# A change to a kernel

A Trainium2 kernel in Tile. Each change is traced through the code before it is run; then its result is given, and at the end why.

## The inputs

From the reference program:

~~~python
D_MODEL = 1024
BATCH = 1
SEQ = 512
DEPTH = 2
GRID_W = 64
CTX_LEN = 256
EPS = 1e-6
NEG_INF = -1e30
MIX_WIDTH = D_MODEL
A_GROUPS = 4
A_CHUNK = 128
A_WIDTH = MIX_WIDTH // 2
A_GDIM = A_WIDTH // A_GROUPS
B_HEADS = 8
B_WIDTH = MIX_WIDTH - A_WIDTH
B_HDIM = B_WIDTH // B_HEADS
NA_ROWS = 8
NA_COLS = 16
NA_QCB = NA_COLS
NA_KCB = 2 * NA_COLS
C_HEADS = 16
C_KV_HEADS = 4
C_HDIM = D_MODEL // C_HEADS
C_QBLOCK = 128
ROPE_THETA = 10000.0
D_FF = 2816
CONV_W = 3
N_EVEN = (DEPTH + 1) // 2
N_ODD = DEPTH // 2
IN_AB = 2 * A_WIDTH + 3 * B_WIDTH
IN_C = (C_HEADS + 2 * C_KV_HEADS) * C_HDIM
HEAD_DIM = 64
MLA_HEADS = 6
MLA_NOPE = 64
MLA_ROPE = 32
MLA_V = 64
MLA_QK = MLA_NOPE + MLA_ROPE
Q_LORA = 256
KV_LORA = 128
SWA_HEADS = 6
SWA_KV_HEADS = 2
SWA_GROUP = SWA_HEADS // SWA_KV_HEADS
WINDOW = 128
SB_HEADS = 4
BLOCK = 128
NUM_BUCKETS = 32
MAX_DISTANCE = 128
MLA_WIDTH = MLA_HEADS * MLA_V
SWA_WIDTH = SWA_HEADS * HEAD_DIM
SB_WIDTH = SB_HEADS * HEAD_DIM
def setup_inputs(seed=0):
    out = dict(first_inputs(seed))
    for name, value in second_inputs(seed + 1).items():
        if name != "x":
            out[name + "_2"] = value
    return out
def setup_inputs(seed=0):
    import zlib
    import numpy as np
    out = dict(_drawn_inputs(seed))
    spreads = {}
    factors = {'a_b_s': 2.946,
     'a_v_g': 5.291,
     'b_rpb': 5.953,
     'c_q_g': 8.0,
     'c_k_g': 8.0,
     'conv_b': 5.393,
     'q_a_norm_2': 8.0,
     'mla_q_norm_2': 8.0,
     'mla_k_norm_2': 8.0,
     'swa_q_norm_2': 7.894,
     'swa_k_norm_2': 8.0,
     'sinks_2': 200.0,
     'rel_bias_2': 2.862}
    for name, (base, spread) in spreads.items():
        noise = np.random.default_rng([zlib.crc32(name.encode()), seed]).standard_normal(out[name].shape)
        drawn = base * np.exp(spread * noise) if base else spread * noise
        out[name] = __import__('jax').numpy.asarray(drawn.astype(out[name].dtype))
    for name, factor in factors.items():
        out[name] = (out[name] * factor).astype(out[name].dtype)
    return out
~~~

## The kernel

This version passes the check below. Parts that the changes do not touch are left out, as marked.

~~~python
import heapq
from contextlib import ExitStack
import numpy as np
import concourse.bass as bass
import concourse.tile as tile
from concourse import mybir
from concourse._compat import with_exitstack
F32 = mybir.dt.float32
F32R = mybir.dt.float32r
I32 = mybir.dt.int32
AF = mybir.ActivationFunctionType
ALU = mybir.AluOpType
# ... lines 13 to 63 left out
def _consts():
# ... lines 65 to 75 left out
    inv = (np.float32(10000.0) ** (-np.arange(16, dtype=np.float32) / np.float32(16))).astype(np.float32)
# ... lines 77 to 85 left out
def weave(main, fill, r=1.0):
    acc = 0.0
    live = True
    for d in main:
        acc += r * d
        while live and acc > 0.0:
            c = next(fill, None)
            live = c is not None
            acc -= c or 0.0
    for _ in fill:
        pass
def chain(*gens):
    for g in gens:
        yield from g
def alternate(*gens):
    live = list(gens)
    while live:
        live = [g for g in live if next(g, live) is not live]
def staged(items, cost=0.5):
    depth = max(len(i) for i in items)
    for s in range(len(items) + depth - 1):
        for i in range(s, s - depth, -1):
            if 0 <= i < len(items) and s - i < len(items[i]):
                items[i][s - i]()
        yield cost
LAG = {
    ("tensor", "tensor"): 0.0, ("tensor", "vector"): 200.0, ("tensor", "scalar"): 200.0, ("vector", "tensor"): 205.0,
    ("vector", "vector"): 128.0, ("vector", "scalar"): 130.0, ("scalar", "tensor"): 230.0, ("scalar", "vector"): 142.0,
    ("scalar", "scalar"): 145.0,
}
TABLES = {"Exp": "e", "Tanh": "et", "Silu": "st", "Sigmoid": "gt", "Sin": "s"}
class _Tile:
    __slots__ = ("tag", "shape", "dtype", "name", "real", "writes", "reads", "ops", "left", "alloc", "slot", "end", "flat")
    def __init__(self, tag, shape, dtype, name, flat=False):
        self.tag, self.shape, self.dtype, self.name, self.flat = tag, shape, dtype, name, flat
        self.real = None
        self.writes, self.reads, self.ops = [], [], []
        self.alloc, self.slot, self.end = False, None, 0.0
class _View:
    __slots__ = ("t", "ap", "steps")
    def __init__(self, t, ap, steps=()):
        self.t, self.ap, self.steps = t, ap, steps
    def _to(self, f):
        return _View(self.t, f(self.ap), self.steps + (f,))
    def __getitem__(self, k):
        return self._to(lambda a: a[k])
    def rearrange(self, s, **kw):
        return self._to(lambda a: a.rearrange(s, **kw))
    def bitcast(self, d):
        return self._to(lambda a: a.bitcast(d))
    def unsqueeze(self, i):
        return self._to(lambda a: a.unsqueeze(i))
    def to_broadcast(self, s):
        return self._to(lambda a: a.to_broadcast(s))
    @property
    def shape(self):
        return self.ap.shape
    @property
    def dtype(self):
        return self.ap.dtype
    def real(self):
        a = self.t.real
        for f in self.steps:
            a = f(a)
        return a
    def box(self):
        if self.t.flat:
            return 0, 1, 0, 1 << 40
        w = 1
        for n in self.t.shape[1:]:
            w *= n
        p0, c0 = divmod(self.ap.offset, w)
        dims = self.ap.ap
        lo = hi = c0
        for s, n in dims[1:]:
            if s < 0:
                lo += s * (n - 1)
            else:
                hi += s * (n - 1)
        return p0, p0 + (dims[0][1] if dims[0][0] else 1), lo, hi + 1
    def free(self):
        n = 1
        for _, c in self.ap.ap[1:]:
# ... lines 169 to 175 stand in the diff
    def __getattr__(self, name):
        return lambda *a, **k: self.s.add(self.eng, name, a, k)
class _Program:
    ENG = ("tensor", "vector", "scalar", "sync", "gpsimd")
    def __init__(self, tc):
        self.tc = tc
        self.ops = []
# ... lines 183 to 188 stand in the diff
        for e in self.ENG:
            setattr(self, e, _Engine(self, e))
    def tag(self, tag, cap, space=None):
        self.caps[tag] = cap
        self.spaces[tag] = space
    def tile(self, tag, shape, dtype, name):
        if tag not in self.caps:
            self.tag(tag, 1)
        key = tuple(shape), dtype
        if key not in self.shapes:
            self.shapes[key] = self.scratch.dram_tensor(f"v{len(self.shapes)}", list(shape), dtype).ap()
# ... lines 200 to 210 stand in the diff
            outs.append(ins.pop())
# ... lines 212 to 218 stand in the diff
                continue
            t = v.t
            if self.spaces[t.tag] == "psum":
                psum = True
                b = (0, 128, 0, 1 << 40)
# ... lines 224 to 234 stand in the diff
        inside = lambda x: p0 <= x[1] and x[2] <= p1 and c0 <= x[3] and x[4] <= c1
        for x in t.writes:
            if x[0] is not o and hit(x) and not (w and t.flat):
                o.pre[x[0].i] = x[0]
        if w:
            for x in t.reads:
                if x[0] is not o and hit(x):
                    o.pre[x[0].i] = x[0]
            if not t.flat:
                t.writes = [x for x in t.writes if not inside(x)]
            t.reads = [x for x in t.reads if not inside(x)]
# ... lines 246 to 283 stand in the diff
    def tails(self):
        tail = [0.0] * len(self.ops)
        for o in reversed(self.ops):
            dma = o.eng in ("sync", "gpsimd")
            tail[o.i] = o.cost + (o.lag + 1200.0 if dma else 0.0) + max(
                (tail[q.i] + self.lag(o.eng, q.eng) for q in o.post), default=0.0)
        return tail
    def order(self, prio=None, window=6000):
        ops = self.ops
        N = len(ops)
        for o in ops:
            o.n, o.ready, o.prio = len(o.pre), 0.0, o.i if prio is None else prio[o.i]
        live = {t: np.zeros(N + 2, np.int32) for t in self.caps}
        slots = {t: [(0.0, i) for i in range(n)] for t, n in self.caps.items()}
        for t in self.made:
            t.alloc, t.end = False, 0.0
            if t.ops:
                t.left = [o.i for o in t.ops]
                live[t.tag][t.left[0]:t.left[-1] + 1] += 1
        for t, a in live.items():
            assert a.max() <= self.caps[t], (t, int(a.max()), int(a.argmax()))
        done = bytearray(N + 1)
        free = {e: 0.0 for e in self.ENG}
        pend = {e: [] for e in self.ENG}
        avail = {e: [] for e in self.ENG}
        parked = {t: [] for t in self.caps}
        far = []
        first = 0
        dma = 0.0
        table = None
        push, pop = heapq.heappush, heapq.heappop
        def enter(o):
            if o.i > first + window:
                push(far, o.i)
            else:
                push(pend[o.eng], (o.ready, o.prio, o.i))
        for o in ops:
            if o.n == 0:
                enter(o)
        out = []
        while len(out) < N:
            best = None
            for e in self.ENG:
                if avail[e]:
                    t = free[e]
                elif pend[e]:
                    t = max(free[e], pend[e][0][0])
                else:
                    continue
                if best is None or t < best[0]:
                    best = t, e
            assert best is not None, "stuck"
            t, e = best
            pe, av = pend[e], avail[e]
            while pe and pe[0][0] <= t:
                x = pop(pe)
                push(av, (x[1], x[2]))
            if not av:
                continue
            o = ops[pop(av)[1]]
            ok = True
            for x in o.tiles:
                if x.alloc:
                    continue
                a = x.left[0]
                if a > first and live[x.tag][first:a].max() >= self.caps[x.tag]:
                    parked[x.tag].append(o)
                    ok = False
                    break
                s = slots[x.tag]
                if s[0][0] > t:
                    push(pe, (s[0][0], o.prio, o.i))
                    ok = False
                    break
            if not ok:
                continue
            for x in o.tiles:
                if not x.alloc:
                    x.alloc = True
                    x.slot = pop(slots[x.tag])[1]
                    a = x.left[0]
                    if a > first:
                        live[x.tag][first:a] += 1
            cost = o.cost
            if o.table is not None and (table is None or table not in o.table):
                cost += 1300.0
                table = o.table[0]
            o.start = t
            free[e] = o.end = t + cost
            if e in ("sync", "gpsimd"):
                dma = max(o.end + 1100.0, dma) + o.lag
                o.end = dma
            out.append(o)
            done[o.i] = 1
            for x in o.tiles:
                x.end = max(x.end, o.end)
                l = x.left
                if len(l) == 1:
                    l.pop()
                    live[x.tag][first:o.i + 1] -= 1
                    push(slots[x.tag], (x.end + 250.0, x.slot))
                else:
                    b = l[-1]
                    l.remove(o.i)
                    if b != o.i:
                        continue
                    live[x.tag][l[-1] + 1:b + 1] -= 1
                if parked[x.tag]:
                    for q in parked[x.tag]:
                        push(avail[q.eng], (q.prio, q.i))
                    parked[x.tag] = []
            for q in o.post:
                q.ready = max(q.ready, o.end + self.lag(e, q.eng))
                q.n -= 1
                if q.n == 0:
                    enter(q)
            if o.i == first:
                while done[first]:
                    first += 1
                while far and far[0] <= first + window:
                    q = ops[pop(far)]
                    push(pend[q.eng], (q.ready, q.prio, q.i))
                for tg in parked:
                    for q in parked[tg]:
                        push(avail[q.eng], (q.prio, q.i))
                    parked[tg] = []
        self.out = out
        return max(o.end for o in out)
    def schedule(self):
        for o in self.ops:
            for p in o.pre.values():
                p.post.append(o)
        return self.order()
    def emit(self, ctx):
        tc = self.tc
        sb = ctx.enter_context(tc.tile_pool(name="sb", bufs=1))
        ps = ctx.enter_context(tc.tile_pool(name="ps", bufs=1, space=PSUM))
        dr = ctx.enter_context(tc.tile_pool(name="dr", bufs=1, space=bass.MemoryType.DRAM))
        pool = {None: sb, "psum": ps, "dram": dr}
        real = lambda v: v.real() if isinstance(v, _View) else v
        ctx.enter_context(tc.manual_schedule())
        for o in sorted(self.out, key=lambda o: (o.start, o.i)):
# ... lines 426 to 432 stand in the diff
        self.specs = []
        self.st = {}
        self.hl = {}
        self.nl = 0
        self.ns = 0
        self.i = 0
    def add(self, key, ap, n, cols=256, g=False):
        self.specs.append((key, ap, n, cols, g))
    def load_to(self, i):
        while self.nl < min(i, len(self.specs)):
            _, ap, n, _, _ = self.specs[self.nl]
            t = self.s.tc.tile("ws", [P, 2048], F32, "ws")
            self.s.nc.sync.dma_start(t[:, :n], ap)
            self.st[self.nl] = t
            self.nl += 1
    def phases(self, i):
        self.load_to(i + 1)
        assert i == self.ns
        self.ns += 1
        nc = self.s.nc
        _, _, n, cols, gen = self.specs[i]
        t = self.st.pop(i)
        if gen:
            return self.phases_g(i, t, n, cols)
        hi = self.s.tc.tile("wh", [P, 2048], F32R, "wh")
        lo = self.s.tc.tile("wl", [P, 2048], F32R, "wl")
        v = lambda a: a[:, :n].rearrange("p (k c) -> p k c", c=cols)
        w = cols // 2
        self.hl[i] = [[v(x)[:, k] for k in range(n // cols)] for x in (hi, lo)]
        def h(j):
            sl = slice(j * w, (j + 1) * w)
            nc.scalar.activation(v(hi)[:, :, sl], v(t)[:, :, sl], AF.Copy)
        def l(j):
            sl = slice(j * w, (j + 1) * w)
            nc.vector.tensor_tensor(v(lo)[:, :, sl], v(t)[:, :, sl], v(hi)[:, :, sl].bitcast(F32), ALU.subtract)
        def last():
            l(1)
            self.load_to(i + 3)
        return [lambda: h(0), lambda: (h(1), l(0)), last]
    def phases_g(self, i, t, n, cols):
        s = self.s
        parts = [s.hl("wg") for _ in range(n // 512)]
        m = 512 // cols
        self.hl[i] = [[parts[k // m][x][:, (k % m) * cols:(k % m + 1) * cols] for k in range(n // cols)] for x in (0, 1)]
        out = []
        for j, (h, l) in enumerate(parts):
            src = t[:, j * 512:(j + 1) * 512]
            out.append(lambda h=h, l=l, src=src: s.split(h, l, src))
        out.append(lambda: self.load_to(i + 3))
        return out
    def split_to(self, i):
        while self.ns < min(i, len(self.specs)):
            for f in self.phases(self.ns):
                f()
    def get(self, key, ahead=True):
        i = self.i
        self.i += 1
        assert self.specs[i][0] == key, (self.specs[i][0], key)
        self.split_to(i + 1)
        if ahead:
            self.load_to(i + 3)
            self.split_to(i + 2)
        return self.hl.pop(i)
    def ahead(self):
        self.split_to(self.i + 2)
    def ahead_phases(self):
        i = self.i + 1
        return self.phases(i) if i == self.ns and i < len(self.specs) else []
class _K:
    def __init__(self, tc, I, out, dbg):
        self.tc = tc
        self.nc = tc
        self.I = I
        self.out = out
        self.dbg = dbg or {}
        self.bg = []
        self.bgq = []
        self.carry = 0.0
        for t, n in (("g", NG), ("ld", NLD), ("X", 8), ("ws", 2), ("wh", 2), ("wl", 2), ("s8", 40), ("s32", 14), ("s64", 2)):
            tc.tag(t, n)
        tc.tag("b", 8, "psum")
        tc.tag("ybd", 1, "dram")
        tc.tag("t5d", 1, "dram")
        self.W = _Weights(self)
    def mm(self, name="mm"):
        return self.tc.tile("b", [P, 512], F32, name)
    def mm2(self, name="U"):
        return [self.mm(name) for _ in range(2)]
    def g(self, name, dtype=F32):
        return self.tc.tile("g", [P, 512], dtype, name)
    def ld(self, name, dtype=F32):
        return self.tc.tile("ld", [P, 512], dtype, name)
    def small(self, n, name, dtype=F32):
        w = 8 if n <= 8 else 32 if n <= 32 else 64
        return self.tc.tile(f"s{w}", [P, w], dtype, name)[:, :n]
    def const(self, shape, name):
        return self.tc.tile(name, shape, F32, name)
    def vec(self, n, a=0, w=None):
        o, ww = VEC[n]
        return self.vecs[:, o + a:o + a + (w or ww - a)]
    def row(self, n, a=0, w=None):
        o, ww = ROW[n]
        return self.rows[:, o + a:o + a + (w or ww - a)]
    def con(self, n, a=0, w=None):
        o, ww = CON[n]
        return self.cons[:, o + a:o + a + (w or ww - a)]
    def dump(self, name, ap, idx=None):
        if name in self.dbg:
            d = self.dbg[name]
            d = d if idx is None else d[idx]
            if ap.dtype != F32:
                ap = ap.bitcast(F32)
            self.nc.sync.dma_start(d, ap)
    def run_bg(self, budget):
        self.carry += budget
        while self.bg and self.carry > 0:
            while len(self.bgq) < 3 and len(self.bgq) < len(self.bg):
                f = self.bg[len(self.bgq)][0]
                self.bgq.append(f() if f else None)
            _, fn, cost = self.bg.pop(0)
            a = self.bgq.pop(0)
            fn(a) if a is not None else fn()
            self.carry -= cost
        if not self.bg:
# ... lines 557 to 565 stand in the diff
        a = self.small(n, "ra")
        b = self.small(n, "rb")
        out.append(y)
        nc.vector.tensor_scalar(a.bitcast(I32), v.bitcast(I32), 1, None, ALU.logical_shift_right)
        yield 0.1
        nc.vector.tensor_scalar(y.bitcast(I32), a.bitcast(I32), -1.0, 1597463007.0, ALU.mult, ALU.add)
        yield 0.1
        for _ in range(3):
            nc.vector.tensor_tensor(a, y, y, ALU.mult)
            yield 0.1
            nc.vector.scalar_tensor_tensor(b, a, -0.5, v, ALU.mult, ALU.mult)
            yield 0.1
            nc.vector.scalar_tensor_tensor(y, b, 1.5, y, ALU.add, ALU.mult)
            yield 0.1
    def rsqrt(self, v, n):
        out = []
        self.run(self.g_rsqrt(v, n, out))
        return out[0]
    def stat_p(self, acc):
        nt = acc.shape[-1] // P
        p = self.mm("st")
        for t in range(nt):
            self.nc.tensor.matmul(p[:, 2 * t:2 * t + 2], acc[:, t * P:(t + 1) * P], self.con("one"), start=True, stop=True)
        return p[:, :2 * nt]
    def g_stat(self, p, n, out):
        nt = p.shape[-1] // 2
        v = self.small(4, "rv")[:, :nt]
        self.nc.vector.tensor_scalar(
            v, p.rearrange("p (t u) -> p t u", u=2)[:, :, 0], 1.0 / n, EPS, ALU.mult, ALU.add)
        yield 0.1
        yield from self.g_rsqrt(v, nt, out)
    def stat_b(self, r):
        nt = r.shape[-1]
        p = self.mm("rb")
        for t in range(nt):
            self.nc.tensor.transpose(p[:, t * P:(t + 1) * P], r[:, t:t + 1].to_broadcast([P, P]), self.con("ident"))
        return p[:, :nt * P]
    def g_row(self, acc, n):
        p = self.stat_p(acc)
        yield 1.2
        out = []
        for i, _ in enumerate(self.g_stat(p, n, out)):
            if i % 6 == 5:
                yield 1.2
        rb = self.stat_b(out[0])
        yield 1.2
        row = self.g("row")[:, :acc.shape[-1]]
        self.nc.scalar.activation(row, rb, AF.Copy)
        yield 0.2
        return row
    def sq_acc(self, acc, x, first):
        nc = self.nc
        if first:
            nc.scalar.activation(acc, x, AF.Square)
        else:
            n = x.shape[-1]
            q = self.g("sq")[:, :n]
            nc.scalar.activation(q, x, AF.Square)
            nc.vector.tensor_tensor(acc, acc, q, ALU.add)
    def apply_items(self, X, rb, A, B, his, los, sl):
        nc = self.nc
        n = sl.stop - sl.start
        def item(k):
            u = []
            def a():
                u.append(self.g("u")[:, :n])
                nc.vector.scalar_tensor_tensor(u[0], X[k][:, sl], A[:, k:k + 1], rb, ALU.mult, ALU.mult)
                nc.scalar.activation(his[k][:, sl], u[0], AF.Identity, bias=B[:, k:k + 1])
            def b():
                nc.vector.scalar_tensor_tensor(
                    los[k][:, sl], u[0], B[:, k:k + 1], his[k][:, sl].bitcast(F32), ALU.add, ALU.subtract)
            return [a, b]
        return [item(k) for k in range(KT)]
    def update_items(self, X, o, rb, G, acc2, sl):
        nc = self.nc
        n = sl.stop - sl.start
        def item(k):
            q, u = [], []
            def z():
                u.append(self.g("u")[:, :n])
# ... lines 646 to 677 left out
    def boundary(self, tail, X, acc, A, B, his, los, first=None, upd=None, fill=None, early=0, rate=0.6):
# ... lines 679 to 703 left out
        def more(c):
            while fill is not None and c > 0:
                d = next(fill, None)
                if d is None:
# ... lines 708 to 719 left out
        if upd is None:
# ... lines 721 to 764 left out
        for _ in range(KT):
# ... lines 766 to 768 left out
        if fill is not None:
# ... lines 770 to 778 left out
    def mod_tasks(self, key, rows, outs, bias, blocks):
# ... lines 780 to 785 left out
        def comp(t, b):
            for i, (c, o) in enumerate(zip(rows, outs)):
                a = self.small(2, "mda")
                for j in range(2):
                    dst = t[j] if i == len(outs) - 1 else self.g("wmj")
                    nc.vector.scalar_tensor_tensor(
                        dst, t[j], 1.0, c[j], ALU.mult, ALU.mult, accum_out=a[:, j:j + 1])
# ... lines 793 to 822 left out
    def times(self, name, a, b):
        t = self.const([P, KT], name)
        if isinstance(b, float):
# ... lines 826 to 829 left out
    def g_lazy(self, gen):
# ... lines 831 to 838 left out
        while True:
            flush()
            g = next(gen, None)
            if g is None:
# ... lines 843 to 848 left out
    def g_proj_f(self, key, streams, post, step=1.2, k0=0):
        hi, lo = self.W.get(key)
        nc = hi[0].shape[1] // P
        def gen():
            for c in range(nc):
                cs = slice(c * P, (c + 1) * P)
                for si, (xh, xl, n) in enumerate(streams):
                    p = self.mm()[:, :n]
                    nk = len(xh)
                    cost = 0.0
                    for k in range(nk):
                        self.mm3(p, hi[k][:, cs], lo[k][:, cs], xh[k], xl[k], k == 0, k == nk - 1)
                        cost += 3 * n / 2400
                        if cost >= step and k < nk - 1:
                            yield cost, ()
                            cost = 0.0
                    phs = [post(c, si, p)]
                    if c == nc - 1 and si == len(streams) - 1:
                        phs.append(self.W.ahead_phases())
                    yield cost, phs
        yield from self.g_lazy(gen())
    def g_proj_t(self, key, streams, post, step=1.2):
        hi, lo = self.W.get(key)
        n = hi[0].shape[1]
        def gen():
            for si, (xh, xl, nt) in enumerate(streams):
                for t in range(nt // P):
# ... lines 876 to 878 left out
                    cost = 0.0
                    for k in range(nk):
                        self.mm3(p, xh[k][:, ts], xl[k][:, ts], hi[k], lo[k], k == 0, k == nk - 1)
                        cost += 3 * n / 2400
                        if cost >= step and k < nk - 1:
                            yield cost, ()
                            cost = 0.0
                    phs = [post(si, t, p)]
                    if t == nt // P - 1 and si == len(streams) - 1:
                        phs.append(self.W.ahead_phases())
                    yield cost, phs
# ... lines 890 to 926 left out
    def layer0(self):
# ... lines 928 to 970 left out
        def g_qk(box):
# ... lines 972 to 987 left out
            def post(c, si, p):
                ph = []
                for h in range(2):
                    if c == 0:
                        ph.append(qpost(h, si, p))
                    elif si == 0:
# ... lines 994 to 997 left out
            yield from self.g_proj_f("in0", st, post)
# ... lines 999 to 1038 left out
        def g_u(u):
            def post(c, si, p):
                us[2 * u + c, si] = self.g("u2")[:, :p.shape[-1]]
                return self.gelu2(us[2 * u + c, si], p)
            yield from self.g_proj_f("in0", st, post)
# ... lines 1044 to 1156 left out
    def g_pipe(self, n, qk, soft, norm, tp, evac, pv, ticks=None):
        stages = ((qk, 0), (tp, 2), (evac, 2), (soft, 0), (norm, 1), (pv, 3))
        for step in range(n + 3):
            for s, lag in stages:
                if s is soft:
                    for f in (ticks or {}).pop(step, ()):
                        f()
                i = step - lag
# ... lines 1165 to 1169 left out
    def g_attn0(self, pr, Q, K, Kl, Qc, Kc, Klc, vl, vc, yd, yc):
# ... lines 1171 to 1180 left out
        items = [("c", h) for h in range(2)] + [(n, h) for n in range(4) for h in range(2)]
# ... lines 1182 to 1203 left out
        def soft(i):
# ... lines 1205 to 1207 left out
            if n == "c":
# ... lines 1209 to 1211 left out
                for t in range(2):
                    ts = slice(t * 256, (t + 1) * 256)
                    nc.scalar.activation(E[:, ts], S[:, ts], AF.Exp, bias=m[:, t:t + 1], accum_out=l[:, t:t + 1])
# ... lines 1215 to 1219 left out
            nc.vector.tensor_scalar(E[:, 256:], S[:, 256:], 1.0, m[:, 0:1], ALU.mult, ALU.max, accum_out=m[:, 1:2])
# ... lines 1221 to 1223 left out
            nc.scalar.activation(E, E, AF.Exp, bias=nm, accum_out=l)
# ... lines 1225 to 1319 left out
    def heads(self, key, n, xh, xl):
        ws, ps = [], []
        def f(h):
            if h == 0:
                for _ in range(n):
                    ws.append(self.W.get(key, False))
# ... lines 1326 to 1338 left out
    def g_ffn(self, kup, kdn, xh, xl, n, post_up, post_dn, bg, first=(), ups=UPS_AHEAD, tail=0):
# ... lines 1340 to 1342 left out
        for pi, (i0, ni) in enumerate(PIECES):
            for i in ups[pi]:
                if i < len(first):
                    ps = first[i]
                else:
                    w = W.get(kup)
# ... lines 1349 to 1352 left out
                last = i == NH - 1 or (ups is UPS_PLAIN and i == ups[pi][-1])
# ... lines 1354 to 1360 left out
                for f in seq:
                    if f is not None:
# ... lines 1363 to 1374 left out
    def tail_units(self, key, n, hh, hl, k0, post):
        out = [[], []]
        for _ in range(n):
            hi, lo = self.W.get(key, False)
            for c in range(hi[0].shape[1] // P):
                cs = slice(c * P, (c + 1) * P)
                for h in range(2):
                    out[h].append(self.tail_group(hi, lo, hh, hl, cs, slice(256 * h, 256 * h + 256), k0, post))
                k0 += 1
        return out
    def tail_group(self, hi, lo, hh, hl, cs, sl, kt, post):
# ... lines 1386 to 1391 left out
        return m, lambda: [f() for f in post(kt, ps[0], sl)]
# ... lines 1393 to 1416 left out
    def layer1(self, sx, sc, tail):
        nc, I, W = self.nc, self.I, self.W
        xh, xl, _ = sx
        ch, cl, _ = sc
# ... lines 1421 to 1425 left out
        for nm in ("c_q_g", "c_k_g"):
            t = self.g("rt" + nm)
            tv = t.rearrange("p (a t f) -> p a t f", a=4, t=4)
            for a, (half, tb) in enumerate(((0, cos), (1, sin), (0, sin), (1, cos))):
                gb = self.row(nm, half * 32, 32).unsqueeze(1).to_broadcast([P, 4, 32])
                nc.vector.tensor_tensor(tv[:, a], tb, gb, ALU.mult)
            tabs.append(tv)
        def g_normrope(xs, nb, tab, outs):
            ss = self.small(16, "hss")[:, :8 * nb]
            raws = []
            hi, lo = W.get("qkv")
# ... lines 1437 to 1467 left out
            def item(j):
# ... lines 1469 to 1488 left out
                return [n, plain] if tab is None else [n, lambda: turn(0), lambda: turn(1)]
            yield from staged([item(j) for j in range(nb)], 0.4)
        V = [self.g("V") for _ in range(3)]
        def vpost(t0):
            def post(si, t, p):
                tt = t0 + t
                return [lambda: nc.scalar.activation(V[tt // 2][:, (tt % 2) * 256:(tt % 2 + 1) * 256], p, AF.Copy)]
            return post
# ... lines 1497 to 1543 left out
        items = [(pair, t, h) for pair in range(8) for t in range(4) for h in range(2)]
# ... lines 1545 to 1576 left out
        def soft(i):
# ... lines 1578 to 1586 left out
            for h in range(2):
# ... lines 1588 to 1590 left out
                nc.scalar.activation(E, st[i - 1 + h][0], AF.Exp, bias=m[:, h:h + 1], accum_out=l[:, 0:1])
                nc.scalar.activation(e, C[:, h * TC:(h + 1) * TC], AF.Exp, bias=m[:, h:h + 1], accum_out=l[:, 1:2])
# ... lines 1593 to 1833 left out
    def mixer2(self, l, tail, acc, A):
# ... lines 1835 to 1873 left out
        def g_lat():
            ss = self.small(8, "lss")
            cq = [self.g("cq") for _ in TT]
            def post(si, t, p):
                def a():
                    q = self.g("sq")
                    nc.scalar.activation(cq[t][:, :256], p, AF.Copy)
                    nc.scalar.activation(q[:, :256], p, AF.Square, accum_out=ss[:, t:t + 1])
                return [a]
            yield from self.g_proj_t(in2, sx, post)
            def post(si, t, p):
                def a():
# ... lines 1886 to 1888 left out
                    nc.scalar.activation(q[:, :128], p[:, :128], AF.Square, accum_out=ss[:, 4 + t:5 + t])
                return [a]
            yield from self.g_proj_t(in2, sx, post)
# ... lines 1892 to 1919 left out
        def g_swin():
# ... lines 1921 to 1924 left out
            for j, (c0, n) in enumerate(((0, 192), (192, 192), (384, 256))):
                def post(si, t, p, j=j, c0=c0, n=n):
# ... lines 1927 to 1939 left out
                yield from self.g_proj_t(in2, sx, post)
# ... lines 1941 to 2033 left out
        for i, nm in enumerate(("mla_q", "mla_k")):
            tv = t_[:, i * 256:(i + 1) * 256].rearrange("p (a t f) -> p a t f", a=4, t=4)
            for a, (half, tb) in enumerate(((0, cos), (1, sin), (0, sin), (1, cos))):
                gb = self.row(nm, l * 32 + half * 16, 16).unsqueeze(1).to_broadcast([P, 4, 16])
# ... lines 2038 to 2159 left out
    def g_attn_mla(self, box, need, tri, O, SC):
        nc = self.nc
        items = [(pr, t, h) for pr in range(3) for t in range(4) for h in range(2)]
# ... lines 2163 to 2171 left out
        def soft(i):
# ... lines 2173 to 2180 left out
            nc.scalar.activation(E[:, :n], E[:, :n], AF.Exp, bias=nm, scale=SC, accum_out=l)
# ... lines 2182 to 2211 left out
    def g_attn_swa(self, l, Q, K, Kl, V, O):
# ... lines 2213 to 2216 left out
        items = [(t, pr) for t in range(4) for pr in range(3)]
# ... lines 2218 to 2239 left out
        def soft(i):
# ... lines 2241 to 2255 left out
            for hh in range(2):
                cs = slice(hh * 256 + 256 - n, hh * 256 + 256)
                nc.scalar.activation(E[:, cs], E[:, cs], AF.Exp, bias=nm[:, hh:hh + 1], accum_out=ll[:, hh:hh + 1])
# ... lines 2259 to 2305 left out
        items = [(pr, t, h) for pr in range(2) for t in range(4) for h in range(2)]
# ... lines 2307 to 2354 left out
    def add(key, name, idx, cols=256, g=0):
        a = I[name]
        for n, u in enumerate(idx):
            W.add(key, a[u], a.shape[2], cols, n < g)
# ... lines 2359 to 2373 left out
        for i, (_, n) in enumerate(SB2_UNITS):
# ... lines 2375 to 2495 left out
def kernel(**inputs):
# ... lines 2497 to 2501 left out
    for n, v in d.items():
        arrays[f"in_{n}"] = v
        I[n] = nc.dram_tensor(f"in_{n}", v.shape, mybir.dt.from_np(v.dtype), kind="ExternalInput").ap()
# ... lines 2505 to 2509 left out
~~~

## The check

Each version is built for the chip and then run in the instruction-level simulator with its race detector on. The run must end, and the outputs must be finite and agree with the reference within bounds. A version can fail by a data race, a semaphore race, a deadlock, NaN or inf, wrong values, a read of memory that it has not written, or a refusal by the build. The simulator fills memory that was never written with NaN and refuses most reads of bytes that still belong to an earlier tile. Tile gives a tile its slot at its first write; tiles of one tag take their slots in the order in which the code first writes them, while other ready work may be reordered; a deadlock over slots is found when the kernel is built.

## Change 1, to the kernel above

~~~diff
--- before.py
+++ after.py
@@ -169,7 +169,7 @@
             n *= c
         return n
 class _Op:
-    __slots__ = ("i", "eng", "name", "args", "kw", "pre", "post", "tiles", "cost", "lag", "table", "prio", "n", "ready", "start", "end")
+    __slots__ = ("i", "eng", "calls", "pre", "post", "tiles", "cost", "lag", "table", "prio", "n", "ready", "start", "end")
 class _Engine:
     def __init__(self, s, eng):
         self.s, self.eng = s, eng
@@ -183,6 +183,7 @@
         self.caps = {}
         self.spaces = {}
         self.made = []
+        self.glued = self.half = None
         import concourse.bacc as bacc
         self.scratch = bacc.Bacc("TRN2", target_bir_lowering=False, num_devices=1)
         self.shapes = {}
@@ -200,11 +201,25 @@
         t = _Tile(tag, tuple(shape), dtype, name, self.spaces[tag] == "dram")
         self.made.append(t)
         return _View(t, self.shapes[key])
+    def glue(self):
+        self.glued = _Op()
+        o = self.glued
+        o.calls, o.pre, o.post, o.tiles, o.cost, o.table = [], {}, [], [], 0.0, None
+    def loose(self):
+        self.glued = None
     def add(self, eng, name, args, kw):
-        o = _Op()
-        o.i, o.eng, o.name, o.args, o.kw = len(self.ops), eng, name, args, kw
-        o.pre, o.post, o.tiles = {}, [], []
-        self.ops.append(o)
+        o = self.glued
+        half = args[0].t if name == "matmul" and args[1].free() == 64 else None
+        if half is not None and half is self.half and len(self.ops[-1].calls) < 4:
+            o = self.ops[-1]
+        self.half = half
+        if o is None or (o.calls and o.eng != eng):
+            o = _Op()
+            o.calls, o.pre, o.post, o.tiles, o.cost, o.table = [], {}, [], [], 0.0, None
+        if not o.calls:
+            o.i, o.eng = len(self.ops), eng
+            self.ops.append(o)
+        o.calls.append((name, args, kw))
         outs = [args[0]]
         ins = list(args[1:])
         if name == "tensor_tensor_reduce":
@@ -212,7 +227,6 @@
         if kw.get("accum_out") is not None:
             outs.append(kw["accum_out"])
         ins += [v for k, v in kw.items() if k != "accum_out"]
-        seen = set()
         psum = False
         for v, w in [(v, False) for v in ins] + [(v, True) for v in outs]:
             if not isinstance(v, _View):
@@ -224,11 +238,10 @@
             else:
                 b = v.box()
             self.touch(o, t, b, w)
-            if t not in seen:
-                seen.add(t)
+            if t not in o.tiles:
                 o.tiles.append(t)
                 t.ops.append(o)
-        self.price(o, psum)
+        self.price(o, name, args, kw, psum)
     def touch(self, o, t, b, w):
         p0, p1, c0, c1 = b
         hit = lambda x: x[1] < p1 and p0 < x[2] and x[3] < c1 and c0 < x[4]
@@ -246,38 +259,37 @@
             t.writes.append((o, *b))
         else:
             t.reads.append((o, *b))
-    def price(self, o, psum):
-        n = o.args[0].free() if isinstance(o.args[0], _View) else 0
-        o.table = None
+    def price(self, o, name, args, kw, psum):
+        views = [v for v in args if isinstance(v, _View)]
+        n = max(v.free() for v in views) if views else 0
         if o.eng == "tensor":
-            if o.name == "transpose":
-                o.cost = 107.0
+            a, b = args[1], args[2]
+            f = a.dtype == F32
+            if name == "transpose":
+                o.cost += 109.0
+            elif f and a.free() == 64:
+                o.cost += b.free() * 1.05
+            elif f:
+                o.cost += max(b.free() / 0.6, 160.0 if b.free() < 16 else 216.0)
             else:
-                a = o.args[1]
-                k = a.ap.ap[0][1]
-                f = o.args[2].dtype == F32
-                n = o.args[2].free()
-                o.cost = n / 2.4 * (4 if f else 1)
-                if f and a.free() == 64:
-                    o.cost /= 2
-                o.cost = max(o.cost, 213.0 if f and a.free() == 128 else 50.0)
+                o.cost += max(b.free() / 2.4, 107.0) + 2.5
         elif o.eng == "scalar":
-            n = max(n, o.args[1].free())
-            o.cost = n * 0.833 + (50 if self.spaces[o.args[1].t.tag] == "psum" else 93)
-            if o.kw.get("accum_out") is not None:
+            o.cost += n * 0.833 + (50 if self.spaces[args[1].t.tag] == "psum" else 93)
+            if kw.get("accum_out") is not None:
                 o.cost += 186
-            f = o.args[2].name if hasattr(o.args[2], "name") else str(o.args[2])
+            f = args[2].name if hasattr(args[2], "name") else str(args[2])
             o.table = TABLES.get(f)
         elif o.eng == "vector":
-            n = max([n] + [v.free() for v in o.args[1:] if isinstance(v, _View)])
-            two = o.name in ("tensor_scalar", "tensor_copy", "memset")
-            ptr = o.name in ("tensor_scalar", "scalar_tensor_tensor") and any(isinstance(v, _View) for v in o.args[2:4][:1 if o.name != "tensor_scalar" else 2])
-            o.cost = n * (0.52 if two and not psum and o.kw.get("accum_out") is None else 1.0417) + 69 + (61 if ptr else 0)
+            fast = name in ("tensor_scalar", "tensor_copy", "memset") and not psum and kw.get("accum_out") is None
+            scal = args[2:4] if name == "tensor_scalar" else args[2:3] if name == "scalar_tensor_tensor" else ()
+            o.cost += n * (0.52 if fast else 1.0417) + 69 + (61 if any(isinstance(v, _View) for v in scal) else 0)
         else:
-            a = o.args[1] if isinstance(o.args[1], _View) else o.args[0]
-            by = a.free() * a.ap.ap[0][1] * 4 if isinstance(a, _View) else 0
+            v = views[0]
             o.cost = 60.0 if o.eng == "sync" else 1030.0
-            o.lag = by / 360.0
+            k = 1
+            for _, c in v.ap.ap:
+                k *= c
+            o.lag = k / 90.0
     @staticmethod
     def lag(p, q):
         return LAG.get((p, q), 910.0 if p in ("sync", "gpsimd") else 220.0)
@@ -426,7 +438,8 @@
             for x in o.tiles:
                 if x.real is None:
                     x.real = pool[self.spaces[x.tag]].tile(list(x.shape), x.dtype, tag=f"{x.tag}{x.slot}", name=x.name)
-            getattr(getattr(tc.nc, o.eng), o.name)(*[real(v) for v in o.args], **{k: real(v) for k, v in o.kw.items()})
+            for name, args, kw in o.calls:
+                getattr(getattr(tc.nc, o.eng), name)(*[real(v) for v in args], **{k: real(v) for k, v in kw.items()})
 class _Weights:
     def __init__(self, s):
         self.s = s
@@ -557,9 +570,11 @@
             self.carry = 0.0
     def mm3(self, out, ahi, alo, bhi, blo, start, stop):
         nc = self.nc
+        nc.glue()
         nc.tensor.matmul(out, ahi, bhi, start=start, stop=False)
         nc.tensor.matmul(out, ahi, blo, start=False, stop=False)
         nc.tensor.matmul(out, alo, bhi, start=False, stop=stop)
+        nc.loose()
     def g_rsqrt(self, v, n, out):
         nc = self.nc
         y = self.small(n, "ry")
~~~

### Trace

1. Hunks in order.
   - `_Op.__slots__` drops `name`, `args`, `kw` and gains `calls`.
   - `_Program.__init__` gains `glued` and `half`.
   - `glue` and `loose` are new, and `add` may append a call to an existing op.
   - `seen` is replaced by `t not in o.tiles`, and `price` takes the call and accumulates cost.
   - The cost formula changes for the tensor engine; those of the other engines are only rewritten.
   - `emit` loops over `o.calls`.
   - `mm3` wraps its three matmuls in `glue`/`loose`.
   - No shape, tag, cap, PSUM tile or semaphore is edited directly. The emitted order changes through the costs and the grouping.

2. New names. `glue` assigns six values to `calls, pre, post, tiles, cost, table`, and the fresh op in `add` does the same. `i` and `eng` are set by `if not o.calls:` before `touch` uses `x[0].i`. `lag` is set only in the `else` branch of `price`, and its readers `tails` and `order` guard on `sync` or `gpsimd`. `n`, `ready`, `prio` are set at the top of `order`, `start` and `end` at scheduling. All are in the slots. `o.name` and `o.args` were read in `price` and `emit`, and both now use the tuple. `nc` in `mm3` is `self.tc`, the object on which `tc.tag` and `tc.tile` are called, so `nc.glue()` reaches `_Program`.

3. `mm3` with a 128-column stationary, by hand. `glue()` makes op G with no calls.
   - Call 1: `half` is None, `o` is G, `o.calls` is empty, so G gets `i = len(self.ops)` and is appended.
   - Calls 2 and 3: `o.calls and o.eng != eng` is false, so both append to G.
   - `loose()` clears it. The next `add` finds None and makes a new op.

   Nothing is added between the three calls, so G is `ops[-1]` throughout.

4. `mm3` with a 64-column stationary. Suppose the previous op already holds 3 calls on the same PSUM tile.
   - Call 1: `half is self.half` and 3 < 4, so it joins that op, which now holds 4.
   - Call 2: 4 < 4 fails, `o` stays at the empty G, which is appended.
   - Call 3: `ops[-1]` is G with one call, so it joins G.

   If the previous op holds one call, all three join it and G is never appended. That leaves no phantom in `ops`, since the append happens only with a call. Can a call be lost or emitted twice? Each `add` runs `o.calls.append` exactly once, so no.

5. Can joining `ops[-1]` create a cycle? It would need an op X that depends on the first call and feeds a later call of the same op. X would have to be added between them. Any intervening `add` sets `self.half = half` to None or to another tile, so the next matmul makes a new op. Every predecessor therefore has a smaller index, and `touch` skips itself by `x[0] is not o`. The engine also agrees, because `self.half` is non-None only after a matmul.

6. Dependency tracking inside one op. For PSUM the box is `(0, 128, 0, 1 << 40)`. The second call's write finds the first call's record, skips the edge because it is the same op, drops the covered record and appends its own. A later reader still meets `o` in `t.writes`. Inputs of all calls are touched as reads of `o`, so a later overwrite waits for the whole group.

7. Accumulation order in a bank. Before the change, whole-tile boxes already gave write-after-write edges between all matmuls on one PSUM tile, so their relative order was program order. `emit` replays `o.calls` in list order, so that remains: `start=start`, then two calls with `start=False`. A `first_mm` clear therefore falls at the same place in the sequence of writes to that tile. The Trainium skill's PSUM page says MATMULs start and complete in program order, so the sums are the same. Joined 64-column calls give adjacency that the scheduler could already produce. Whether some of them use different row tiles is in left-out lines. The change alters no operand positions.

8. Slot bookkeeping. `t.ops` must hold each op once, because `l.remove(o.i)` and `len(l) == 1` count entries. `if t not in o.tiles` ensures this across calls; `_Tile` defines no equality, so the test is identity. Indices stay increasing because only `ops[-1]` grows. Could grouping raise the live count over `caps`, for instance 8 for `b`? A group writes one output tile when it comes from `half`, and `mm3` also has one `out`. Its inputs were written by earlier ops and were already live at the group's first call. No new tile starts inside a group after another ends, so the asserted maximum does not grow.

9. Several unallocated tiles of one tag in one op would defeat the single test of `s[0][0]`. In a group only the output can be unallocated, since reads depend on their writers. The check stays sufficient.

10. Costs. Could a zero cost put a dependent at the same start, in the wrong place? The tensor-to-tensor lag is 0.0, but the tensor cost is at least `b.free() * 1.05`, or 109.0 for a transpose, so it is positive. Vector adds 69, scalar 50 or 93, and DMA at least 60. Starts of dependents are strictly later, and `sorted(... (o.start, o.i))` remains topological.

11. A different schedule and slot reuse. A slot is returned at `x.end + 250.0`, and a new tile takes it only when `s[0][0] <= t`. Every access to the old tile thus starts before the new tile's first one, whatever the costs are. With one buffer per `f"{x.tag}{x.slot}"`, the emitted order contains no slot cycle. The "stuck" assertion is guarded by the `live` test, which counts op indices and not nanoseconds.

12. `price` operands. `views[0]` in the DMA branch needs a positional view: `load_to` passes the tile first, `dump` passes it second, and both give one. The product over `v.ap.ap` divided by 90 equals the old bytes over 360. `args[2]` exists for the printed matmul and transpose calls. DMA calls in left-out lines cannot be inspected. For scalar, `args[1].t` and `args[2]` were read before as well. `memset` has its output view, so `max` has an argument.

13. Weighing. The edit changes the scheduler's grouping and cost model, and data order is held by edges plus the semaphores that Tile generates. The riskiest new access is the append to `self.ops[-1]` through `half`. It is closed by `self.half = half`, which resets on every other call, and by `if t not in o.tiles`. No fault was found. The remaining doubt is the unseen call sites and the new schedule, and the forecast is a pass.

Verdict before the run: it passes the check (chance of passing: 93 in 100).

### Result

The version read memory that it had not written, or went out of bounds.

~~~text
RuntimeError: Attempt to read data for sbuf tensor wl_11422 (id: 1834) accessed memory that's potentially conflicting with
  - wl_11055 (line 440, id: 1762)
~~~

## Trying a fix

The read of wl_11422 reaches bytes still owned by wl_11055, so a read was likely emitted before the write that covers those bytes. `order` picks `t = free[e]` whenever `avail[e]` is not empty and never compares it with `o.ready`. With free 500 and a ready time of 1000, an op enters `avail` at 1000. If it is parked and pushed back, or if another op popped before it is refused, the next pass starts it at 500. `emit` sorts by `o.start`, so this reader can precede its writer. The flaw is older; the new costs in `price` and the grouping likely exposed it. The repair must supply an emission order that respects dependencies and slots. `self.out` does: an op enters it only after its predecessors, and a slot returns only after its last user.

~~~diff
--- before.py
+++ after.py
@@ -435,5 +435,5 @@
         real = lambda v: v.real() if isinstance(v, _View) else v
         ctx.enter_context(tc.manual_schedule())
-        for o in sorted(self.out, key=lambda o: (o.start, o.i)):
+        for o in self.out:
             for x in o.tiles:
                 if x.real is None:
~~~

Every predecessor is appended to `self.out` before `q.n` reaches 0, and a slot is popped only after the old tile's last op was appended. Emission in that order closes the early read. Each engine keeps its sequence, since `free[e]` only grows; only the interleaving between engines changes, and no cap or space total does. The risk left is a second fault hidden by this one, or a different cause for the early read. Chance of passing: 88 in 100.

The patched version passed the check.

The pass shows that emitting in `self.out` order closes the early read; the patched version was not run on a chip. The patch cures the fault and keeps the grouping and the prices. It gives up only the interleaving of engines by start time. Which op inverted, and whether the new costs or the grouping exposed it, stay guesses. `order` still hands out starts before `o.ready`, so its modelled times can still be too early; `t = free[e]` is the place to mend them.

## Why change 1 failed

The rule comes from the code: the emitted order must place each op after its predecessors. With `sorted(self.out, key=lambda o: (o.start, o.i))`, that holds only if no op gets a `start` before that of a predecessor; a `start` at or after `ready` is enough for it. `self.out` itself needs no such condition.

Before the change nothing in the code protected these lines; the kernel's old costs and ops gave an order that passed.

A chip would be harmed too: the emitted order itself puts the read first, so the matmul would take the earlier tile's data.

The trace in hindsight. Step 10 went wrong: "Starts of dependents are strictly later". It checked that costs are positive but assumed `o.start >= o.ready`. It did not follow the two refusals that set `ok = False` and reach a `continue` with `free[e]` left alone, nor `push(avail[q.eng], (q.prio, q.i))`, which drops the ready time.

Step 11 inherits the error. `s[0][0] > t` guards only an op that allocates; a reader of an already allocated tile may start at a stale time, before that tile's writer. Step 13 repeats it in "data order is held by edges": with a stale start, an edge does not keep the order that the sort emits. The patched version emits in the order in which the ops were scheduled, each after its predecessors.

Step 10 also misstates the minimum tensor cost: the final branch charges `max(b.free() / 2.4, 107.0) + 2.5`, less than `b.free() * 1.05` at 512 columns (215.8 against 537.6). Costs are positive all the same.

To carry over. When a change alters the costs or grouping fed to a list scheduler whose output is sorted by start time, check that no path that refuses, retries or unparks an op lets an op start before one of its predecessors (a start at or after its ready time is enough), or emit in the order in which the ops were scheduled; positive costs alone do not make the sorted order topological.
